# A change to a kernel

A Trainium2 kernel in raw Bass. Each change is traced through the code before it is run; then its result is given, and at the end why.

## The inputs

From the reference program:

~~~python
D_MODEL = 1024
BATCH = 1
SEQ = 512
DEPTH = 1
CHUNK = 64
Q_BLOCK = 128
POOL_WIDTH = D_MODEL // 2
POOL_WINDOWS = (2, 4, 8, 16)
N_POOL_GROUPS = len(POOL_WINDOWS)
POOL_GROUP = POOL_WIDTH // N_POOL_GROUPS
SB_HEAD_DIM = 64
SB_HEADS = (D_MODEL // 2) // SB_HEAD_DIM
SB_WIDTH = SB_HEADS * SB_HEAD_DIM
IN_WIDTH = POOL_WIDTH + 3 * SB_WIDTH
N_BRANCHES = 2
D_FF = 4 * D_MODEL
RMS_EPS = 1e-6
DEPTH_2 = 2
MIX_WIDTH = D_MODEL
MLA_HEADS = 8
MLA_NOPE_DIM = 64
MLA_ROPE_DIM = 32
MLA_V_DIM = 64
MLA_Q_LORA = 384
MLA_KV_LORA = 256
MLA_WIDTH = MLA_HEADS * MLA_V_DIM
ROPE_THETA = 10000.0
CONV_CH = MIX_WIDTH - MLA_WIDTH
CONV_GROUPS = 8
CONV_K = 31
IN_COLS = MLA_Q_LORA + MLA_KV_LORA + MLA_ROPE_DIM + 2 * CONV_CH
D_FF_2 = 2816
FFN_CONV_K = 3
EPS = 1e-6
_drawn_inputs = setup_inputs
def setup_inputs(seed=0):
    out = dict(first_inputs(seed))
    for name, value in second_inputs(seed + 1).items():
        if name != "x":
            out[name + "_2"] = value
    return out
def setup_inputs(seed=0):
    import zlib
    import numpy as np
    out = dict(_drawn_inputs(seed))
    spreads = {}
    factors = {'g_pre_mix': 2.958,
     'pool_scale': 4.649,
     'b_gate': 8.0,
     'g_post_mix': 3.762,
     'g_pre_mlp': 4.089,
     'g_post_mlp': 4.772,
     'g_mix_2': 8.0,
     'g_q_2': 8.0,
     'g_kv_2': 8.0,
     'b_dw_conv_2': 7.993,
     'g_conv_ln_2': 32.679,
     'b_conv_ln_2': 29.356,
     'g_ffn_2': 7.875,
     'b_dw_ffn_2': 8.0,
     'g_final_2': 7.784}
    for name, (base, spread) in spreads.items():
        noise = np.random.default_rng([zlib.crc32(name.encode()), seed]).standard_normal(out[name].shape)
        drawn = base * np.exp(spread * noise) if base else spread * noise
        out[name] = __import__('jax').numpy.asarray(drawn.astype(out[name].dtype))
    for name, factor in factors.items():
        out[name] = (out[name] * factor).astype(out[name].dtype)
    return out
~~~

## The kernel

This version passes the check below. Parts that the changes do not touch are left out, as marked.

~~~python
from contextlib import ExitStack
import concourse.bass as bass
from concourse import mybir
P = 128
D = 1024
S = 512
KT = D // P
FIRST_TURNED = 6
TT = S // P
# ... lines 10 to 15 stand in the diff
PAIRS = HALF // (2 * HEAD)
WINDOWS = (2, 4, 8, 16)
LEFT = 16
FF1 = 4096
F1T = FF1 // P
F1G = FF1 // CW
Q0 = (0, P, P, 3 * P)
L_OFF = (P + 6 * P, P + 3 * P, P, 0)
# ... lines 24 to 58 left out
C_PRE, C_PSC, C_BG, C_POST, C_PMLP, C_QMLP = 0, 8, 12, 28, 36, 44
N_ROWS1 = 52
L_MIX, L_GQ, L_GKV, L_BDW, L_GLN, L_BLN, L_FFN, L_BFF = 0, 8, 11, 13, 17, 21, 25, 33
L_LAST = 77
N_ROWS2 = L_LAST + len(LAST_TAPS) * (HALF // P)
L_TAP, L_FTAP = 128, 256
# ... lines 65 to 71 left out
N_OUT = N_PB1 + HT
N_UP = N_OUT + 2 * KT
# ... lines 74 to 142 left out
def two_blocks(nc, x, g_pre_mix, w_in, w_pool_mix, pool_scale, w_br_pool, w_br_sb, w_gate, b_gate,
# ... lines 144 to 146 left out
    with ExitStack() as ctx:
        def sb(name, shape, dt=F32):
            return ctx.enter_context(nc.sbuf_tensor(name, shape, dt))
        def sem(name):
            return ctx.enter_context(nc.semaphore(name))
# ... lines 152 to 168 left out
        x_t = sb("x_t", [P, KT, S])
        h_hi = sb("h_hi", [P, KT, S], F32R)
        h_lo = sb("h_lo", [P, KT, S], F32R)
        w_raw = sb("w_raw", [P, SLOTS, CW])
        w_hi = sb("w_hi", [P, SLOTS, CW], F32R)
        w_lo = sb("w_lo", [P, SLOTS, CW], F32R)
# ... lines 175 to 180 left out
        ones = sb("ones", [P, P])
        tri = sb("tri", [P, 2, P], F32R)
        cols1 = sb("cols1", [P, N_ROWS1])
# ... lines 184 to 189 left out
        sq = sb("sq", [P, 4, S])
        tri_f = sq[:, 3, 0:2 * P].rearrange("p (a n) -> p a n", a=2)
        ssum = sb("ssum", [P, S])
        var = sb("var", [P, S])
        rs0 = sb("rs0", [P, S])
        rs1 = sb("rs1", [P, S])
        rstd = sb("rstd", [P, 2, S])
        tok = sb("tok", [P, 8, TT])
        soft = sb("soft", [P, 4, 4])
        eps_col = sb("eps_col", [P, 1])
# ... lines 200 to 224 left out
        mixg = arena[:, 0:8, :]
        xinc = arena[:, 8:12, :]
        act1 = arena
        relu = sq
        x_sq = arena[:, 12:20, :]
# ... lines 230 to 255 left out
        trig_q = (arena[:, 4, :], rstd[:, 1, :])
# ... lines 257 to 259 left out
        pts = [arena[:, n, :] for n in range(4)] + [sq[:, n, :] for n in range(4)]
        kq_hi, kq_lo = ([[h[:, 2 * q + hd, :] for hd in range(2)] for q in range(2)] for h in (h_hi, h_lo))
        kk_hi, kk_lo = ([[h[:, 4 + 2 * q + hd, :] for hd in range(2)] for q in range(2)] for h in (h_hi, h_lo))
# ... lines 263 to 266 left out
        zp = arena_flat[:, 22 * S:22 * S + 4 * ZPAD].rearrange("p (j n) -> p j n", j=4)
        cz = arena[:, 27:31, :]
        y_out = arena[:, 8:16, :].rearrange("p (t a) n -> p t (a n)", t=TT)
        y_sq = arena[:, 18:26, :]
        gain_fin = arena[:, 30:32, :].rearrange("p a n -> p (a n)")
        bank_a = ctx.enter_context(nc.psum_tensor("bank_a", [P, 4, S], F32))
        bank_b = ctx.enter_context(nc.psum_tensor("bank_b", [P, 4, S], F32))
# ... lines 274 to 279 stand in the diff
        conv_banks = (bank_a[:, 0, :], bank_b[:, 3, :], bank_b[:, 1, :], bank_b[:, 1, :])
        def x_bank(f):
            return bank_a[:, f, :] if f < 4 else bank_b[:, f - 2, :] if f < FIRST_TURNED else bank_a[:, f - FIRST_TURNED, :]
        def q_bank(i, hd):
            return first_q_banks[hd] if i == 0 else next_q_banks[hd]
        def k_bank(i):
            return first_k_bank if i == 0 else next_k_bank
# ... lines 287 to 304 left out
        w_used = sem("w_used")
# ... lines 306 to 315 left out
        cols_out = sem("cols_out")
        sq_ready = sem("sq_ready")
        sq_added = sem("sq_added")
        stat_ready = sem("stat_ready")
        var_ready = sem("var_ready")
        ln_ready = sem("ln_ready")
        guess_ready = sem("guess_ready")
# ... lines 323 to 328 stand in the diff
        stage_round = sem("stage_round")
        stage_ready = sem("stage_ready")
        u_out = sem("u_out")
        v_out = sem("v_out")
        qk_out = sem("qk_out")
        vt_made = sem("vt_made")
        z_ready = sem("z_ready")
# ... lines 336 to 362 left out
        mix_out = sem("mix_out")
        xinc_ready = sem("xinc_ready")
        x_new = sem("x_new")
        x_new1 = sem("x_new1")
        xg_round = sem("xg_round")
        xg_ready = sem("xg_ready")
# ... lines 369 to 426 left out
        def _(sp_):
# ... lines 428 to 569 left out
            sp_.dma_start(gain_fin, g_final.rearrange("(a d) -> a d", a=1).broadcast_to((P, D))).then_inc(gain_land, 16)
# ... lines 571 to 577 left out
        def _(pool):
            steps = 0
            def made(ins):
# ... lines 581 to 599 left out
            def add_squares(count, before_sq, before_add, before_stat):
                for t in range(1, count):
                    pool.wait_ge(sq_ready, before_sq + t + 1)
                    if t == 1 and before_stat:
                        pool.wait_ge(stat_ready, before_stat)
                    if t > 1:
                        pool.wait_ge(sq_added, before_add + t - 1)
                    nc.gpsimd.tensor_tensor(ssum[:, :], sq[:, 0, :] if t == 1 else ssum[:, :], sq[:, t % 4, :],
                                            ALU.add).then_inc(sq_added, 1)
# ... lines 609 to 613 left out
            def pool_group(g):
# ... lines 615 to 620 left out
                src, d, turn = u_pad[:, g, :], 1, 0
                while d < w:
                    lo = LEFT - (w - 2 * d)
                    dst = wsum[:, turn % 2, :]
                    pstep(nc.gpsimd.tensor_tensor(dst[:, lo:LEFT + S], src[:, lo:LEFT + S], src[:, lo - d:LEFT + S - d],
                                                  ALU.add))
                    src, d, turn = dst, 2 * d, turn + 1
                pstep(nc.gpsimd.tensor_tensor(head16[:, 0:w], src[:, LEFT:LEFT + w], consts[:, 4:4 + w], ALU.mult))
                pstep(nc.gpsimd.tensor_tensor(pooled[:, g, 0:w], head16[:, 0:w], pooled[:, g, 0:w], ALU.subtract))
                dst = wsum[:, turn % 2, LEFT + w:LEFT + S]
                pstep(nc.gpsimd.tensor_scalar(dst, src[:, LEFT + w:LEFT + S], 1.0 / w, None, ALU.mult))
                nc.gpsimd.tensor_tensor(pooled[:, g, w:S], dst, pooled[:, g, w:S], ALU.subtract).then_inc(pool_ready, 1)
                pool.wait_ge(pool_ready, g + 1)
            pool.wait_ge(pos_land, 32)
            pool.wait_ge(pool_step, 1)
# ... lines 636 to 641 stand in the diff
                pool.wait_ge(sq_added, added0 + KT - 1)
                def diagonals(j):
                    for r in range(GROUPS):
                        if j > 0:
                            pool.wait_ge(diag_used, was[diag_used.name] + (j - 1) * GROUPS + r + 1)
                        c = L_TAP + r * (HALF // LANES) + j * SHIFTS
                        taps = cols_all[:, l, c:c + SHIFTS].unsqueeze(2).broadcast_to((P, SHIFTS, LANES))
# ... lines 649 to 652 left out
                add_squares(KVT, sq0 + KT, added0 + KT - 1, was["stat_ready"] + 1)
                add_squares(QT, sq0 + KT + KVT, added0 + KT + KVT - 2, was["stat_ready"] + 2)
# ... lines 655 to 657 left out
                pool.wait_ge(stat_ready, was["stat_ready"] + 4)
                add_squares(KT, sq0 + KT + KVT + QT + HT, added0 + KT + KVT + QT + HT - 4, was["stat_ready"] + 4)
        @block.scalar
        def _(act):
            def split1(n, i=0, per=0):
                s = n % SLOTS
                act.wait_ge(w_land[s], i * (16 * per // SLOTS) + landed1(n))
                if n >= SLOTS:
                    act.wait_ge(w_used, i * per + (n - SLOTS + 1))
                nc.scalar.activation(w_hi[:, s, :], w_raw[:, s, :], ACT.Copy).then_inc(w_round, 1)
            def rsqrt_guess(number):
                act.wait_ge(var_ready, number)
                nc.scalar.activation(rs0[:, :], var[:, :], ACT.Ln).then_inc(ln_ready, 1)
                act.wait_ge(ln_ready, number)
                nc.scalar.activation(rs1[:, :], rs0[:, :], ACT.Exp, scale=-0.5).then_inc(guess_ready, 1)
            def square(src, t, before_sq, before_add):
                if t >= 4:
                    act.wait_ge(sq_added, before_add + max(t - 4, 1))
                nc.scalar.activation(sq[:, t % 4, :], src, ACT.Square).then_inc(sq_ready, 1)
            def tokens_guess(number, c):
                act.wait_ge(tok_step, 5 * number + 2)
                nc.scalar.activation(tok[:, 3, c], tok[:, 2, c], ACT.Ln).then_inc(tok_guess, 1)
                act.wait_ge(tok_guess, 2 * number + 1)
                nc.scalar.activation(tok[:, 4, c], tok[:, 3, c], ACT.Exp, scale=-0.5).then_inc(tok_guess, 1)
# ... lines 682 to 688 left out
            def input_squares(t):
                act.wait_ge(x_land[t], 16)
                nc.scalar.activation(x_junk[t], x_in[t], ACT.Square, accum_out=tok[:, 0, t:t + 1]).then_inc(tok_sq, 1)
            def input_hi(f):
                act.wait_ge(xt_made, f + 1)
                nc.scalar.activation(h_hi[:, f, :], x_bank(f), ACT.Copy,
                                     scale=cols1[:, C_PRE + f:C_PRE + f + 1]).then_inc(h_round, 1)
            def input_copy(f):
                act.wait_ge(h_ready, f + 1)
                nc.scalar.activation(x_t[:, f, :], x_bank(f), ACT.Copy).then_inc(xt_out, 1)
# ... lines 699 to 711 left out
            nc.scalar.activation(tok[:, 3, :], tok[:, 2, :], ACT.Ln).then_inc(in_guess, 1)
            act.wait_ge(in_guess, 1)
            nc.scalar.activation(tok[:, 4, :], tok[:, 3, :], ACT.Exp, scale=-0.5).then_inc(in_guess, 1)
# ... lines 715 to 723 left out
            nc.scalar.activation(tri[:, :, :], tri_f, ACT.Copy).then_inc(tri_made, 1)
            def round_qk(i):
                for n, (dst, src) in enumerate(((q_hi[i % 2], q_f), (k_hi[i % 2], k_f))):
                    act.wait_ge(qk_out, 2 * i + n + 1)
                    nc.scalar.activation(dst, src, ACT.Copy).then_inc(stage_round, 1)
# ... lines 729 to 743 left out
            for g in range(STEPS + 1):
                m = g - 1
                ended = ended_in(g - 1) if g else [("uv", 0, 2)]
                if g == STEPS - 1:
                    act.wait_ge(pool_ready, HT)
                    for t in range(HT):
                        nc.scalar.activation(pool_hi[:, t, :], pooled[:, t, :], ACT.Copy).then_inc(pool_round, 1)
# ... lines 751 to 753 left out
                if g < STEPS:
# ... lines 755 to 758 left out
                    nc.scalar.activation(la[:, g % 2, 0:n], la[:, g % 2, 0:n], ACT.Exp, scale=-1.0).then_inc(soft_step, 1)
                    act.wait_ge(soft_step, 2 * g + 2)
                    nc.scalar.activation(la[:, g % 2, 0:n], la[:, g % 2, 0:n], ACT.Ln, bias=1.0).then_inc(soft_ready, 1)
                if g >= 1:
                    act.wait_ge(c_ready, m + 1)
                    nc.scalar.activation(at[:, m % 2, 0:z_size(m)], bank_a[:, m % 2, 0:z_size(m)], ACT.Exp).then_inc(attn_exp, 1)
                if g < STEPS:
                    off = L_OFF[3 - g % 4]
                    act.wait_ge(sp_step, 2 * g + 2)
                    nc.scalar.activation(l_hi[:, g // 4 % 2, off:off + n], sp[:, g % 2, 0:n], ACT.Copy).then_inc(l_round, 1)
                if g >= 1:
# ... lines 770 to 772 left out
                    nc.scalar.activation(at_hi[:, m % 2, 0:z_size(m)], at[:, m % 2, 0:z_size(m)], ACT.Copy).then_inc(attn_round, 1)
# ... lines 774 to 784 left out
            def round_o(t):
                act.wait_ge(o_out, 2 * t + 2)
                nc.scalar.activation(o_hi[:, t, :], o_f[:, t, :], ACT.Copy).then_inc(o_round, 1)
# ... lines 788 to 794 left out
            def sigmoid_gates(q):
                for t in range(4 * q, 4 * q + 4):
                    nc.scalar.activation(gates[:, t, :], gates[:, t, :], ACT.Sigmoid,
                                         bias=cols1[:, C_BG + t:C_BG + t + 1]).then_inc(gate_ready, 1)
            split1(N_SB0 + HT - 1)
            act.wait_ge(w_used, N_MIX + 1)
            for g in range(HT):
                nc.scalar.activation(h_hi[:, HT + g, :], bank_b[:, g, :], ACT.Copy,
                                     scale=cols1[:, C_PSC + g:C_PSC + g + 1]).then_inc(y_round, 1)
# ... lines 804 to 813 left out
            def merge_hi(half):
                for j in range(4):
                    act.wait_ge(merge_ready, 4 * half + j + 1)
                    nc.scalar.activation(h_hi[:, 4 * half + j, :], merged[:, j % 2, :], ACT.Copy).then_inc(merge_round, 1)
# ... lines 818 to 822 left out
            for k in range(HT):
                split1(N_OUT + k)
            act.wait_ge(w_used, N_PB1 + HT)
            merge_hi(1)
            for k in range(N_OUT + SLOTS, N_OUT + KT + SLOTS):
                split1(k)
            nc.scalar.preload_act_table_set(LN_EXP)
            def x_square(f):
                nc.scalar.activation(x_sq[:, f, :], x_t[:, f, :], ACT.Square).then_inc(sq_ready, 1)
# ... lines 832 to 838 stand in the diff
            def post_guess(number):
                act.wait_ge(stat_ready, number)
                if number == 1:
                    act.wait_ge(eps_set, 1)
                nc.scalar.activation(rs0[:, :], bank_a[:, 0, :], ACT.Ln, scale=1.0 / D, bias=eps_col[:, :]).then_inc(ln_ready, 1)
                act.wait_ge(ln_ready, number)
                nc.scalar.activation(rs1[:, :], rs0[:, :], ACT.Exp, scale=-0.5).then_inc(guess_ready, 1)
# ... lines 846 to 859 stand in the diff
            def up1_out(g, i=0, gper=0):
                set_ = sets[g % 2]
                act.wait_ge(w_used, i * (gper * KT) + (N_UP + g * KT + KT))
                for j in range(4):
                    t = 4 * g + j
                    if t >= 4:
                        act.wait_ge(a_ready, i * (4 * gper) + (t - 3))
                    nc.scalar.activation(relu[:, j, :], set_[:, j, :], ACT.Relu).then_inc(relu_out, 1)
                split1(N_UP + SLOTS + (1 + g) * KT, i, gper * KT)
                for j in range(4):
                    t = 4 * g + j
                    act.wait_ge(relu_out, i * (4 * gper) + (t + 1))
                    nc.scalar.activation(relu[:, j, :], relu[:, j, :], ACT.Square).then_inc(relu_sq, 1)
                for k in range(1, 4):
                    split1(N_UP + SLOTS + (1 + g) * KT + k, i, gper * KT)
            for k in range(4, KT):
                split1(N_UP + SLOTS + k)
# ... lines 877 to 883 left out
            def act_split(acts, k, first=0, i=0):
                act.wait_ge(a_ready, i * 4 + (first + k + 1))
                nc.scalar.activation(as_hi[:, k % 4, :], acts[:, i * 4 + k, :], ACT.Copy).then_inc(as_round, 1)
# ... lines 887 to 899 left out
            def split_layer(l, n, i=0, per=0):
                s, c = (first_chunk(l) + n) % SLOTS, width2(n)
                act.wait_ge(w_land[s], i * (16 * pieces2(n) * per // SLOTS) + landed2(l, n))
                act.wait_ge(w_used, i * per + (first_chunk(l) + n - SLOTS + 1))
                nc.scalar.activation(w_hi[:, s, 0:c], w_raw[:, s, 0:c], ACT.Copy).then_inc(w_round, 1)
# ... lines 905 to 911 left out
            for l in range(DEPTH2):
# ... lines 913 to 916 left out
                for f in range(KT):
                    if l == 0:
                        act.wait_ge(x_new1, KT + f + 1)
                    else:
                        act.wait_ge(x_new, was["x_new"] - KT + f + 1)
                    nc.scalar.activation(h_hi[:, f, :], x_t[:, f, :], ACT.Copy,
                                         scale=cols_all[:, l, L_MIX + f:L_MIX + f + 1]).then_inc(xg_round, 1)
# ... lines 924 to 972 left out
                def base(j):
# ... lines 974 to 976 left out
                    nc.scalar.activation(conv_part[j % 2], conv_banks[j], ACT.Identity,
                                         bias=cols_all[:, l, L_BDW + j:L_BDW + j + 1]).then_inc(conv_out, 1)
                act.wait_ge(w_used, was[w_used.name] + M_Q + KT)
                for t in range(QT):
                    nc.scalar.activation(lat_hi[:, t, :], bank_b[:, t, :], ACT.Copy,
                                         scale=cols_all[:, l, L_GQ + t:L_GQ + t + 1]).then_inc(lat_round, 1)
# ... lines 983 to 1015 left out
                for g in range(BLOCKS + TURN_LAG + 1):
                    i, m = g // (2 * TT), g % (2 * TT)
                    n = g - EXP_LAG
                    if 0 <= n < BLOCKS:
# ... lines 1020 to 1023 left out
                        nc.scalar.activation(prob[:, b, :], s_banks[n % 2], ACT.Exp,
                                             bias=soft[:, 1, b:b + 1], accum_out=soft[:, 2, b:b + 1]).then_inc(p_exp, 1)
# ... lines 1026 to 1061 left out
                for j in range(HT):
# ... lines 1063 to 1065 left out
                    nc.scalar.activation(un[:, j, :], conv[:, j, :], ACT.Silu, scale=cols_all[:, l, L_GLN + j:L_GLN + j + 1],
                                         bias=cols_all[:, l, L_BLN + j:L_BLN + j + 1]).then_inc(silu_ready, 1)
# ... lines 1068 to 1073 left out
                def input_hi(turn):
                    f = UP_ORDER[turn]
                    act.wait_ge(x_new, was["x_new"] + turn + 1)
                    nc.scalar.activation(h_hi[:, f, :], x_t[:, f, :], ACT.Copy,
                                         scale=cols_all[:, l, L_FFN + f:L_FFN + f + 1]).then_inc(xg_round, 1)
# ... lines 1079 to 1092 left out
                def mid_and_silu(g, i=0, gper=0):
                    if g:
                        act.wait_ge(a_ready, was[a_ready.name] + i * (2 * gper) + 2 * g)
                    for j in range(4):
                        tile = i * (2 * gper) + (2 * g + j % 2 + F2T * (j // 2))
                        act.wait_ge(z_out, was[z_out.name] + i * (4 * gper) + (4 * g + j + 1))
                        nc.scalar.activation(cz[:, j, :], zp[:, j, 1:1 + S], ACT.Identity,
                                             scale=cols_all[:, l, bass.ds(tile + (L_FTAP + 2 * F2T), 1)],
                                             bias=cols_all[:, l, bass.ds(tile + L_BFF, 1)]).then_inc(z_mid, 1)
# ... lines 1102 to 1147 left out
        def _(dve):
            def tt(out_, a, b, op):
                return nc.vector.tensor_tensor(out_, a, b, op)
            def stt(out_, a, s, b, op0, op1):
                return nc.vector.scalar_tensor_tensor(out=out_, in0=a, scalar=s, in1=b, op0=op0, op1=op1)
            def rest(out_, full, hi):
                return tt(out_, full, hi.bitcast(F32), ALU.subtract)
            def split_lo(n, c=CW, i=0, per=0):
                s = n % SLOTS
                dve.wait_ge(w_round, i * per + (n + 1))
                rest(w_lo[:, s, 0:c], w_raw[:, s, 0:c], w_hi[:, s, 0:c]).then_inc(w_split, 1)
            def rstd_of(number, bank, slot, width=D, beside=None):
                if beside is not None:
                    beside()
                    dve.wait_ge(ln_ready, number)
                dve.wait_ge(stat_ready, number)
                nc.vector.tensor_scalar(var[:, :], bank, 1.0 / width, EPS, ALU.mult, ALU.add).then_inc(var_ready, 1)
                dve.wait_ge(guess_ready, number)
                tt(rs0[:, :], rs1[:, :], rs1[:, :], ALU.mult).then_inc(newton, 1)
                dve.wait_ge(newton, 2 * number - 1)
                stt(rs0[:, :], rs0[:, :], -0.5, var[:, :], ALU.mult, ALU.mult).then_inc(newton, 1)
                dve.wait_ge(newton, 2 * number)
                stt(rstd[:, slot, :], rs0[:, :], 1.5, rs1[:, :], ALU.add, ALU.mult).then_inc(rstd_ready, 1)
# ... lines 1171 to 1182 left out
            def add_square(t, before_sq, before_add, before_stat, wide_ring=False):
                if t == 0:
                    return
                ring = x_sq if wide_ring else sq
                at_ = t if wide_ring else t % 4
                dve.wait_ge(sq_ready, before_sq + t + 1)
                if t == 1 and before_stat:
                    dve.wait_ge(stat_ready, before_stat)
                if t > 1:
                    dve.wait_ge(sq_added, before_add + t - 1)
                tt(ssum[:, :], ring[:, 0, :] if t == 1 else ssum[:, :], ring[:, at_, :], ALU.add).then_inc(sq_added, 1)
# ... lines 1194 to 1364 left out
            for g in range(HT):
                dve.wait_ge(y_round, g + 1)
                stt(h_lo[:, HT + g, :], bank_b[:, g, :], cols1[:, C_PSC + g:C_PSC + g + 1],
                    h_hi[:, HT + g, :].bitcast(F32), ALU.mult, ALU.subtract).then_inc(y_ready, 1)
# ... lines 1369 to 1378 left out
            def attention_gated(half):
                dve.wait_ge(w_used, (N_SB0, N_SB1)[half] + HT)
                for j in range(4):
                    dve.wait_ge(gate_ready, (0, 8)[half] + j + 1)
                    tt(t_sb[:, j, :], bank_a[:, j, :], gates[:, 8 + 4 * half + j, :], ALU.mult).then_inc(sb_out, 1)
            def merge(half):
                dve.wait_ge(w_used, (N_PB0, N_PB1)[half] + HT)
                for j in range(5):
                    if j < 4:
                        dve.wait_ge(gate_ready, (4, 12)[half] + j + 1)
                        tt(t_pb[:, j % 2, :], bank_b[:, j, :], gates[:, 4 * half + j, :], ALU.mult).then_inc(pb_out, 1)
                    if j >= 1:
                        dve.wait_ge(merge_round, 4 * half + j)
                        rest(h_lo[:, 4 * half + j - 1, :], merged[:, (j - 1) % 2, :],
                             h_hi[:, 4 * half + j - 1, :]).then_inc(merge_split, 1)
                    if j < 4:
                        dve.wait_ge(pb_out, 4 * half + j + 1)
                        dve.wait_ge(sb_out, 4 * half + j + 1)
                        tt(merged[:, j % 2, :], t_pb[:, j % 2, :], t_sb[:, j, :], ALU.add).then_inc(merge_ready, 1)
# ... lines 1398 to 1412 left out
            def post_out(f, col):
                nc.vector.tensor_scalar(mixg[:, f, :], bank_a[:, f, :], cols1[:, col + f:col + f + 1],
                                        None, ALU.mult).then_inc(mix_out, 1)
            def x_update(slot, turn, gains, col, squares, beside=None):
                def xinc_of(f):
                    if f < 4:
                        dve.wait_ge(mix_out, 4 * turn + f + 1)
                        tt(xinc[:, f % 4, :], mixg[:, f, :], rstd[:, slot, :], ALU.mult).then_inc(xinc_ready, 1)
                    else:
                        stt(xinc[:, f % 4, :], bank_b[:, f % 4, :], cols1[:, col + f:col + f + 1], rstd[:, slot, :],
                            ALU.mult, ALU.mult).then_inc(xinc_ready, 1)
                xinc_of(0)
                for f in range(KT):
                    dve.wait_ge(xinc_ready, turn * KT + f + 1)
                    tt(x_t[:, f, :], x_t[:, f, :], xinc[:, f % 4, :], ALU.add).then_inc(x_new1, 1)
                    if f + 1 < KT:
                        xinc_of(f + 1)
                    if 2 <= f < 4:
                        add_square(f - 1, *squares, True)
                    dve.wait_ge(xg_round, turn * KT + f + 1)
                    stt(h_lo[:, f, :], x_t[:, f, :], gains[:, f:f + 1],
                        h_hi[:, f, :].bitcast(F32), ALU.mult, ALU.subtract).then_inc(xg_ready, 1)
                    beside(f)
                for t in range(3, KT):
                    add_square(t, *squares, True)
            for f in range(4):
                dve.wait_ge(sq_ready, f + 1)
                add_square(f, 0, 0, 0)
# ... lines 1441 to 1456 stand in the diff
                    t = 4 * g + j
                    if j == 1:
                        split_lo(N_UP + SLOTS + (1 + g) * KT, CW, i, gper * KT)
                    dve.wait_ge(relu_sq, i * (4 * gper) + (t + 1))
                    tt(act1[:, i * (4 * gper) + t, :], relu[:, j, :], r2, ALU.mult).then_inc(a_ready, 1)
                for k in range(1, 4):
                    split_lo(N_UP + SLOTS + (1 + g) * KT + k, CW, i, gper * KT)
            for k in range(4, KT):
                split_lo(N_UP + SLOTS + k)
            rstd_of(2, bank_b[:, 3, :], 0)
            dve.wait_ge(rstd_ready, 2)
            tt(r2, rstd[:, 0, :], rstd[:, 0, :], ALU.mult).then_inc(r2_ready, 1)
# ... lines 1469 to 1503 left out
            dve.wait_ge(rstd_ready, 3)
# ... lines 1505 to 1513 left out
            for l in range(DEPTH2):
                was = before(l)
                m0, sq0, added0, norm0 = first_chunk(l), was["sq_ready"], was["sq_added"], was["var_ready"]
                def input_lo(f, number, col):
                    dve.wait_ge(xg_round, was["xg_round"] + number)
                    stt(h_lo[:, f, :], x_t[:, f, :], cols_all[:, l, col + f:col + f + 1], h_hi[:, f, :].bitcast(F32),
                        ALU.mult, ALU.subtract).then_inc(xg_ready, 1)
                def x_add(f, set_):
                    tt(x_t[:, f, :], x_t[:, f, :], set_[:, f % 4, :], ALU.add).then_inc(x_new, 1)
                if l > 0:
                    dve.wait_ge(w_used, m0 - 2)
                    for f in range(KT + 1):
                        if f == 4:
# ... lines 1527 to 1529 left out
                            dve.wait_ge(w_used, m0)
# ... lines 1531 to 1731 left out
                def ffn_tiles(g, i=0, gper=0):
# ... lines 1733 to 1738 left out
                    for tap, done in ((0, z_tap), (2, z_conv)):
                        for j in range(4):
# ... lines 1741 to 1743 left out
                            stt(cz[:, j, :], zp[:, j, tap:tap + S],
                                cols_all[:, l, bass.ds(tile + (L_FTAP + tap * 2 * F2T), 1)], cz[:, j, :],
                                ALU.mult, ALU.add).then_inc(done, 1)
# ... lines 1747 to 1757 left out
                dve.wait_ge(rstd_ready, norm0 + 5)
# ... lines 1759 to 1796 left out
        def _(pe):
            def use(n, i=0, per=0):
                pe.wait_ge(w_split, i * per + (n + 1))
                return n % SLOTS
            def mm3(out_, a_hi, a_lo, b_hi, b_lo, start, stop, loose=False):
                nc.tensor.matmul(out_, a_hi, b_hi, start=start, stop=False, skip_group_check=loose)
                nc.tensor.matmul(out_, a_hi, b_lo, start=False, stop=False, skip_group_check=loose)
                return nc.tensor.matmul(out_, a_lo, b_hi, start=False, stop=stop, skip_group_check=loose)
            def wide(set_, s, b_hi, b_lo, start, stop, tiles=4, late=None):
                order = list(range(tiles))
                if late is not None:
                    order.remove(late[0])
                    order.append(late[0])
                for j in order:
                    if late is not None and j == late[0]:
                        pe.wait_ge(late[1], late[2])
                    c = slice(j * P, j * P + P)
                    last = mm3(set_[:, j, :], w_hi[:, s, c], w_lo[:, s, c], b_hi, b_lo, start, stop)
                last.then_inc(w_used, 1)
            def total(bank, added):
                pe.wait_ge(sq_added, added)
                nc.tensor.matmul(bank, ones[:, :], ssum[:, :], start=True, stop=True).then_inc(stat_ready, 1)
            def total_squares(before_sq, before_add, before_mix, last_first):
                def of_sum(start):
                    pe.wait_ge(sq_added, before_add + KT - 2)
                    return nc.tensor.matmul(bank_a[:, 0, :], ones[:, :], ssum[:, :], start=start, stop=not start)
                def of_last(start):
                    pe.wait_ge(sq_ready, before_sq + KT)
                    return nc.tensor.matmul(bank_a[:, 0, :], ones[:, :], sq[:, 3, :], start=start, stop=not start)
                pe.wait_ge(mix_out, before_mix + 1)
                if last_first:
                    of_last(True)
                    of_sum(False).then_inc(stat_ready, 1)
# ... lines 1830 to 1835 stand in the diff
                    c = slice(j * P, j * P + P)
                    for k in range(2):
                        last = mm3(bank_b[:, j, :], w_hi[:, two[k], c], w_lo[:, two[k], c], b_hi[k], b_lo[k], False, k == 1)
                        if j == 3:
                            last.then_inc(w_used, 1)
                    if j < 3:
                        last.then_inc(post_made, 1)
# ... lines 1843 to 1858 left out
            def fill(n):
# ... lines 1860 to 1880 left out
                last.then_inc(w_used, 1)
# ... lines 1882 to 1921 left out
            for n in range(AHEAD - 1):
# ... lines 1923 to 1929 left out
                if n == 2:
                    pe.wait_ge(xt_out, 3)
                    pe.wait_ge(diag_in, TT)
                    nc.tensor.matmul(bank_a[:, 2, :], ones[:, :], rstd_diag, start=True, stop=True).then_inc(spread_in, 1)
# ... lines 1934 to 1955 left out
            last.then_inc(w_used, 1)
# ... lines 1957 to 1959 left out
            for k in range(HT):
# ... lines 1961 to 1975 left out
                wide(bank_a, s, o_hi[:, k, :], o_lo[:, k, :], k == 0, k == HT - 1,
                     late=(3, o_out, 2 * PAIRS) if k == 0 else None)
            pe.wait_ge(cols_out, 1 + 3 * DEPTH2)
            for k in range(HT):
                s = use(N_PB0 + k)
                wide(bank_b, s, h_hi[:, HT + k, :], h_lo[:, HT + k, :], k == 0, k == HT - 1)
            pe.wait_ge(sb_out, 4)
            for k in range(HT):
                s = use(N_SB1 + k)
                wide(bank_a, s, o_hi[:, k, :], o_lo[:, k, :], k == 0, k == HT - 1)
            pe.wait_ge(pb_out, 4)
            for k in range(HT):
                s = use(N_PB1 + k)
                wide(bank_b, s, h_hi[:, HT + k, :], h_lo[:, HT + k, :], k == 0, k == HT - 1)
            for half, branch_out in enumerate((sb_out, pb_out)):
                pe.wait_ge(branch_out, 8)
# ... lines 1992 to 2011 stand in the diff
                pe.wait_ge(relu_out, i * 8 + 4)
                up1(bank_a, 2, i, 2)
                pe.wait_ge(relu_out, i * 8 + 8)
            up1(bank_b, F1G - 1)
            def down_pair(n, p, first, last, as_before, i=0):
                for c in range(2 if last and n == N_DOWN else 4):
                    k, half = pair_of(c)
                    s = use(n + 4 * p + c, i, 8)
                    pe.wait_ge(as_ready, i * 4 + (as_before + 2 * p + k + 1))
                    wide(sets[half], s, as_hi[:, (2 * p + k) % 4, :], as_lo[:, (2 * p + k) % 4, :],
                         first and k == 0, last and k == 1)
                if last and n == N_DOWN:
                    last_two(N_END1 - 2, [as_hi[:, (2 * p + k) % 4, :] for k in range(2)], [as_lo[:, (2 * p + k) % 4, :] for k in range(2)])
            def down_all(n, pairs, as_before, out_of_set, emptied):
                pe.wait_ge(out_of_set, emptied)
                s = use(n)
# ... lines 2028 to 2046 left out
            def token_chunk(half, s, k):
                for t in range(TT):
                    last = token_tile(t, half, s, k)
                last.then_inc(w_used, 1)
# ... lines 2051 to 2087 left out
            for l in range(DEPTH2):
                was = before(l)
                m0, added0, norm0 = first_chunk(l), was["sq_added"], was["var_ready"]
                def project(set_, n0, tiles, late=None):
                    for k in range(KT):
                        s = use(m0 + n0 + k)
                        pe.wait_ge(xg_ready, was[xg_ready.name] + k + 1)
# ... lines 2095 to 2302 left out
~~~

## The check

Each version is built for the chip and then run in the instruction-level simulator with its race detector on. The run must end, and the outputs must be finite and agree with the reference within bounds. A version can fail by a data race, a semaphore race, a deadlock, NaN or inf, wrong values, a read of memory that it has not written, or a refusal by the build. The simulator fills memory that was never written with NaN and refuses most reads of bytes that still belong to an earlier tile. The race detector takes semaphore waits and drains, with what follows from them, as order. Queue order serves between TensorE's matmuls and transposes, except in the row-tile case below; on another engine it does not order a compute instruction's write after an earlier compute instruction's read, whatever the distance. It also counts as data races, when nothing orders them, two engines on one PSUM bank and 32-partition quadrant, reads included; two matmuls from different row tiles of one tiling mode into one bank and quadrant; and two Pool instructions in which different Q7 cores both read or both write the same 16 partitions, the cores being counted from each operand's start partition. A wait on an engine's compute instruction covers its earlier compute instructions. Most reads of SBUF or PSUM bytes last written under another tensor's name are refused, padding included.

## Change 1, to the kernel above

~~~diff
--- before.py
+++ after.py
@@ -10,6 +10,7 @@
 EPS = 1e-6
 SLOTS = 4
 CW = 512
+FRONT, BACK = slice(0, S // 2), slice(S // 2, S)
 HALF = D // 2
 HT = HALF // P
 HEAD = 64
@@ -274,6 +275,7 @@
         sets = (bank_a, bank_b)
         def y_bank(t, half):
             return sets[half][:, t, :]
+        mix_parts_b = bank_b[:, :, :].rearrange("p (h a) n -> p h (a n)", h=2).rearrange("p h (j n) -> p h j n", j=4)
         s_banks = (bank_a[:, 2, :], bank_a[:, 3, :])
         first_q_banks, first_k_bank = (bank_b[:, 1, :], bank_b[:, 2, :]), bank_b[:, 0, :]
         next_q_banks, next_k_bank = (bank_b[:, 3, :], bank_b[:, 2, :]), bank_b[:, 2, :]
@@ -323,6 +325,19 @@
         newton = sem("newton")
         rstd_ready = sem("rstd_ready")
         post_made = sem("post_made")
+        front_made = sem("front_made")
+        front_sq = sem("front_sq")
+        front_added = sem("front_added")
+        front_stat = sem("front_stat")
+        front_ln = sem("front_ln")
+        front_guess = sem("front_guess")
+        front_var = sem("front_var")
+        front_newton = sem("front_newton")
+        front_rstd = sem("front_rstd")
+        front_inc = sem("front_inc")
+        front_new = sem("front_new")
+        front_round = sem("front_round")
+        front_ready = sem("front_ready")
         eps_set = sem("eps_set")
         h_round = sem("h_round")
         h_ready = sem("h_ready")
@@ -636,6 +651,12 @@
             for g in range(HT):
                 pool.wait_ge(u_out, g + 1)
                 pool_group(g)
+            pool.wait_ge(stat_ready, 1)
+            for t in range(1, 4):
+                pool.wait_ge(sq_ready, KT + t + 1)
+                pool.wait_ge(sq_added, KT - 1 + t - 1)
+                nc.gpsimd.tensor_tensor(ssum[:, :], x_sq[:, 0, :] if t == 1 else ssum[:, :], x_sq[:, t, :],
+                                        ALU.add).then_inc(sq_added, 1)
             for l in range(DEPTH2):
                 was = before(l)
                 sq0, added0 = was["sq_ready"], was["sq_added"]
@@ -832,7 +853,7 @@
             def post_squares(tiles, number, last_chunk, before_sq, before_add):
                 for f in tiles:
                     if f >= 4 and f < KT - 1:
-                        act.wait_ge(post_made, 3 * number + f - 3)
+                        act.wait_ge(post_made, number + f - 3)
                     else:
                         act.wait_ge(w_used, last_chunk + 1)
                     square(sets[f // 4][:, f % 4, :], f, before_sq, before_add)
@@ -846,14 +867,47 @@
             post_squares(range(4), 0, N_OUT + KT - 1, 0, 0)
             for k in range(N_OUT + KT + SLOTS, N_UP + 2):
                 split1(k)
-            post_squares(range(4, KT), 0, N_UP - 1, 0, 0)
+            def stat_bank(c):
+                return bank_a[:, 0 if c == FRONT else 1, c]
+            def ln_of(c, made):
+                nc.scalar.activation(rs0[:, c], stat_bank(c), ACT.Ln, scale=1.0 / D, bias=eps_col[:, :]).then_inc(made, 1)
+            def guess_of(c, made):
+                nc.scalar.activation(rs1[:, c], rs0[:, c], ACT.Exp, scale=-0.5).then_inc(made, 1)
+            def var_of(c, made):
+                nc.scalar.activation(var[:, c], stat_bank(c), ACT.Identity, scale=1.0 / D, bias=eps_col[:, :]).then_inc(made, 1)
+            def round_new(f, c, new, made):
+                act.wait_ge(new, f + 1)
+                nc.scalar.activation(h_hi[:, f, c], x_t[:, f, c], ACT.Copy,
+                                     scale=cols1[:, C_PMLP + f:C_PMLP + f + 1]).then_inc(made, 1)
+            act.wait_ge(sq_added, 3)
+            for a in range(2):
+                act.wait_ge(front_made, a + 1)
+                nc.scalar.activation(sq[:, a, :], bank_b[:, a, :], ACT.Square).then_inc(front_sq, 1)
+            act.wait_ge(front_stat, 1)
+            act.wait_ge(eps_set, 1)
+            ln_of(FRONT, front_ln)
+            act.wait_ge(front_ln, 1)
+            guess_of(FRONT, front_guess)
+            var_of(FRONT, front_var)
+            act.wait_ge(post_made, 1)
+            nc.scalar.activation(sq[:, 2, :], bank_b[:, 2, :], ACT.Square).then_inc(sq_ready, 2)
+            act.wait_ge(w_used, N_UP)
+            nc.scalar.activation(sq[:, 3, :], bank_b[:, 3, :], ACT.Square).then_inc(sq_ready, 2)
+            round_new(0, FRONT, front_new, front_round)
+            act.wait_ge(stat_ready, 1)
+            ln_of(BACK, ln_ready)
+            act.wait_ge(ln_ready, 1)
+            guess_of(BACK, guess_ready)
+            var_of(BACK, var_ready)
+            round_new(1, FRONT, front_new, front_round)
             split1(N_UP + 2)
-            post_guess(1)
             split1(N_UP + 3)
-            for f in range(KT):
-                act.wait_ge(x_new1, f + 1)
-                nc.scalar.activation(h_hi[:, f, :], x_t[:, f, :], ACT.Copy,
-                                     scale=cols1[:, C_PMLP + f:C_PMLP + f + 1]).then_inc(xg_round, 1)
+            for f in range(2):
+                round_new(f, BACK, x_new1, xg_round)
+            for f in range(2):
+                x_square(f)
+            for f in range(2, KT):
+                round_new(f, slice(0, S), x_new1, xg_round)
                 if 3 <= f < KT - 1:
                     split1(N_UP + f + 1)
                 x_square(f)
@@ -1441,16 +1495,69 @@
                 post_out(f, C_POST)
             for n in range(N_OUT + KT + SLOTS, N_UP + 2):
                 split_lo(n)
-            for f in range(4, KT - 1):
-                add_square(f, 0, 0, 0)
-            rstd_of(1, bank_a[:, 0, :], 1, D, lambda: split_lo(N_UP + 2))
+            def add_front(f):
+                dve.wait_ge(front_sq, 1)
+                if f == 4:
+                    dve.wait_ge(sq_added, 3)
+                else:
+                    dve.wait_ge(front_added, f - 4)
+                tt(ssum[:, FRONT], ssum[:, FRONT], sq[:, 0, FRONT if f == 4 else BACK], ALU.add).then_inc(front_added, 1)
+            def inc_new(f, c, made):
+                if f < 4:
+                    tt(xinc[:, f % 4, c], mixg[:, f, c], rstd[:, 1, c], ALU.mult).then_inc(made, 1)
+                else:
+                    stt(xinc[:, f % 4, :].rearrange("p (h n) -> p h n", h=2), mix_parts_b[:, :, f - 4, :],
+                        cols1[:, C_POST + f:C_POST + f + 1], rstd[:, 1, :].rearrange("p (h n) -> p h n", h=2),
+                        ALU.mult, ALU.mult).then_inc(made, 1)
+            def add_new(f, c, inc, made):
+                dve.wait_ge(inc, f + 1)
+                tt(x_t[:, f, c], x_t[:, f, c], xinc[:, f % 4, c], ALU.add).then_inc(made, 1)
+            def lo_new(f, c, rounded, made):
+                dve.wait_ge(rounded, f + 1)
+                stt(h_lo[:, f, c], x_t[:, f, c], cols1[:, C_PMLP + f:C_PMLP + f + 1],
+                    h_hi[:, f, c].bitcast(F32), ALU.mult, ALU.subtract).then_inc(made, 1)
+            for f in range(4, 6):
+                add_front(f)
+            dve.wait_ge(front_guess, 1)
+            tt(rs0[:, FRONT], rs1[:, FRONT], rs1[:, FRONT], ALU.mult).then_inc(front_newton, 1)
+            dve.wait_ge(front_newton, 1)
+            dve.wait_ge(front_var, 1)
+            stt(rs0[:, FRONT], rs0[:, FRONT], -0.5, var[:, FRONT], ALU.mult, ALU.mult).then_inc(front_newton, 1)
+            dve.wait_ge(front_newton, 2)
+            stt(rstd[:, 1, FRONT], rs0[:, FRONT], 1.5, rs1[:, FRONT], ALU.add, ALU.mult).then_inc(front_rstd, 1)
+            dve.wait_ge(mix_out, 4)
+            dve.wait_ge(front_rstd, 1)
+            inc_new(0, FRONT, front_inc)
+            add_new(0, FRONT, front_inc, front_new)
+            inc_new(1, FRONT, front_inc)
+            lo_new(0, FRONT, front_round, front_ready)
+            add_new(1, FRONT, front_inc, front_new)
+            dve.wait_ge(guess_ready, 1)
+            tt(rs0[:, BACK], rs1[:, BACK], rs1[:, BACK], ALU.mult).then_inc(newton, 1)
+            dve.wait_ge(newton, 1)
+            dve.wait_ge(var_ready, 1)
+            stt(rs0[:, BACK], rs0[:, BACK], -0.5, var[:, BACK], ALU.mult, ALU.mult).then_inc(newton, 1)
+            lo_new(1, FRONT, front_round, front_ready)
+            dve.wait_ge(newton, 2)
+            stt(rstd[:, 1, BACK], rs0[:, BACK], 1.5, rs1[:, BACK], ALU.add, ALU.mult).then_inc(rstd_ready, 1)
             dve.wait_ge(rstd_ready, 1)
-            def up_split(e):
-                if e == 1:
-                    split_lo(N_UP + 3)
-                elif 3 <= e < KT - 1:
-                    split_lo(N_UP + e + 1)
-            x_update(1, 0, cols1[:, C_PMLP:C_PMLP + KT], C_POST, (KT, KT - 1, 1), up_split)
+            inc_new(0, BACK, xinc_ready)
+            add_new(0, BACK, xinc_ready, x_new1)
+            inc_new(1, BACK, xinc_ready)
+            lo_new(0, BACK, xg_round, xg_ready)
+            add_new(1, BACK, xinc_ready, x_new1)
+            inc_new(2, slice(0, S), xinc_ready)
+            lo_new(1, BACK, xg_round, xg_ready)
+            split_lo(N_UP + 2)
+            for f in range(2, KT):
+                add_new(f, slice(0, S), xinc_ready, x_new1)
+                if f + 1 < KT:
+                    inc_new(f + 1, slice(0, S), xinc_ready)
+                lo_new(f, slice(0, S), xg_round, xg_ready)
+                if f < KT - 1:
+                    split_lo(N_UP + f + 1)
+            for t in range(4, KT):
+                add_square(t, KT, KT - 1, 1, True)
             r2 = rstd[:, 1, :]
             def up1_act(g, i=0, gper=0):
                 for j in range(4):
@@ -1830,6 +1937,54 @@
                 else:
                     of_sum(True).then_inc(sq_added, 1)
                     of_last(False).then_inc(stat_ready, 1)
+            def up_part(s, k, c):
+                for j in (0, 2, 3, 1):
+                    if k == 0 and j == 1 and c == FRONT:
+                        pe.wait_ge(ln_ready, 1)
+                        pe.wait_ge(var_ready, 1)
+                    r = slice(j * P, j * P + P)
+                    last = mm3(bank_a[:, j, c], w_hi[:, s, r], w_lo[:, s, r], h_hi[:, k, c], h_lo[:, k, c], k == 0 and c == FRONT,
+                               k == KT - 1, True)
+                return last
+            def mix_part(chunks, j, c):
+                r = slice(j * P, j * P + P)
+                for k in chunks:
+                    s = (N_OUT + KT + k) % SLOTS
+                    last = mm3(mix_parts_b[:, 0 if c == FRONT else 1, j, :], w_hi[:, s, r], w_lo[:, s, r], h_hi[:, k, c], h_lo[:, k, c],
+                               k == 0 and j % 2 == 0, k == KT - 1, True)
+                    if k >= KT - 2 and j == 3 and c == BACK:
+                        last.then_inc(w_used, 1)
+                return last
+            def mix_end():
+                def of_squares(src, c, start, stop):
+                    return nc.tensor.matmul(bank_a[:, 0 if c == FRONT else 1, c], ones[:, :], src, start=start, stop=stop)
+                two = range(KT - 2, KT)
+                use(N_UP - 1)
+                mix_part(two, 0, FRONT)
+                mix_part(two, 1, FRONT).then_inc(front_made, 1)
+                mix_part(two, 2, FRONT)
+                mix_part(two, 3, FRONT).then_inc(front_made, 1)
+                mix_part(two, 0, BACK)
+                pe.wait_ge(mix_out, 1)
+                pe.wait_ge(front_added, 2)
+                of_squares(ssum[:, FRONT], FRONT, True, False)
+                pe.wait_ge(front_sq, 2)
+                of_squares(sq[:, 1, FRONT], FRONT, False, False)
+                of_squares(sq[:, 1, BACK], FRONT, False, True).then_inc(front_stat, 1)
+                mix_part(two, 1, BACK).then_inc(post_made, 1)
+                mix_part(two, 2, BACK)
+                mix_part(two, 3, BACK)
+                pe.wait_ge(mix_out, 2)
+                pe.wait_ge(sq_added, 3)
+                of_squares(ssum[:, BACK], BACK, True, False)
+                for a in range(2):
+                    pe.wait_ge(sq_ready, 6 + 2 * a)
+                    for c in (FRONT, BACK):
+                        last = of_squares(sq[:, 2 + a, c], BACK, False, a == 1 and c == BACK)
+                        if a == 1 and c == BACK:
+                            last.then_inc(stat_ready, 1)
+                        else:
+                            last.then_inc(sq_added, 1)
             def last_two(n, b_hi, b_lo):
                 two = [use(n), use(n + 1)]
                 for j in range(4):
@@ -1992,20 +2147,38 @@
                 for k in range(KT - 2 * half):
                     s = use(N_OUT + half * KT + k)
                     pe.wait_ge(merge_split, k + 1)
-                    wide(sets[half], s, h_hi[:, k, :], h_lo[:, k, :], k == 0, k == KT - 1)
-            last_two(N_UP - 2, [h_hi[:, k, :] for k in (KT - 2, KT - 1)],
-                     [h_lo[:, k, :] for k in (KT - 2, KT - 1)])
-            total_squares(0, 0, 0, False)
+                    if half == 0:
+                        wide(bank_a, s, h_hi[:, k, :], h_lo[:, k, :], k == 0, k == KT - 1)
+                    else:
+                        for j in range(4):
+                            mix_part([k], j, FRONT)
+                        for j in range(4):
+                            last = mix_part([k], j, BACK)
+                        last.then_inc(w_used, 1)
+            mix_end()
+            def up1_parts():
+                use(N_UP + 1)
+                pe.wait_ge(mix_out, 4)
+                pe.wait_ge(front_ln, 1)
+                pe.wait_ge(front_var, 1)
+                for k in range(2):
+                    pe.wait_ge(front_ready, k + 1)
+                    up_part((N_UP + k) % SLOTS, k, FRONT)
+                for k in range(2):
+                    pe.wait_ge(xg_ready, k + 1)
+                    up_part((N_UP + k) % SLOTS, k, BACK).then_inc(w_used, 1)
+                for k in range(2, KT):
+                    s = use(N_UP + k)
+                    pe.wait_ge(xg_ready, k + 1)
+                    up_part(s, k, FRONT)
+                    up_part(s, k, BACK).then_inc(w_used, 1)
             def up1(set_, g, i=0, gper=0, late=None):
                 for k in range(KT):
                     s = use(N_UP + g * KT + k, i, gper * KT)
                     if g == 0:
                         pe.wait_ge(xg_ready, k + 1)
                     wide(set_, s, h_hi[:, k, :], h_lo[:, k, :], k == 0, k == KT - 1, late=late if k == 0 else None)
-            pe.wait_ge(var_ready, 1)
-            pe.wait_ge(ln_ready, 1)
-            pe.wait_ge(mix_out, 4)
-            up1(bank_a, 0)
+            up1_parts()
             total(bank_b[:, 3, :], 2 * (KT - 1))
             with pe.Fori(0, F1G // 2 - 1) as i:
                 up1(bank_b, 1, i, 2, (3, var_ready, 2))
~~~

### Trace

**Step 1. Hunks.**
- `FRONT, BACK = slice(0, 256), slice(256, 512)`.
- `mix_parts_b`: view of `bank_b`, `[p, h, j, 256]`; half h, tile j lies in bank 2h + j//2, columns (j%2)*256.
- Thirteen new `front_*` semaphores.
- Pool: three adds over `x_sq` into `ssum`, waiting on `stat_ready`, `sq_ready`, `sq_added`.
- `post_squares`: wait becomes `number + f - 3`.
- ACT: the first norm's squares, guess and variance, and the rounding, split into halves.
- DVE: `add_front`, `inc_new`, `add_new`, `lo_new` replace `add_square` 4..6, `rstd_of(1)` and `x_update(.., 0, ..)`; last squares are added from t = 4.
- PE: `up_part`, `mix_part`, `mix_end` added; `last_two`, `total_squares(0, 0, 0, False)` and `up1(bank_a, 0)` replaced on the first pass.

**Step 2. Layout and accumulate bits of `mix_part`.** Front tiles 4 and 5 share bank_b 0, 6 and 7 bank 1; back halves use banks 2 and 3. Could the second tile of a bank lose its sum? `start` is `k == 0 and j % 2 == 0`. For k = 0, j = 0 clears the bank's bits; j = 1 with start false finds clear bits and overwrites. From k = 1 on nothing starts, so both accumulate. The Trainium skill's PSUM page allows exactly this: first flag only on the first matmul in the bank, disjoint columns. Closed.

**Step 3. `up_part` bits.** `start` is `k == 0 and c == FRONT`. The FRONT start clears all 512 columns' bits, including any left by `of_squares` in bank_a 1 BACK. k = 1 FRONT adds; k = 0 BACK then overwrites on clear bits and k = 1 BACK adds. Sound.

**Step 4. Bank conflicts around the statistics.** `of_squares` for FRONT writes bank_a 0 after `mix_out >= 1`; for BACK bank_a 1 after `mix_out >= 2`. ACT reads bank 0 after `front_stat`, while PE works in bank_b 2, 3 and bank_a 1. ACT squares bank_b 0 after `front_made` 1, bank_b 1 after 2, bank_b 2 after `post_made` 1 and bank_b 3 after `w_used >= N_UP`; PE has finished each. `up1_parts` rewrites bank_a 0 after `front_ln` and `front_var`, and j = 1 comes last, behind `ln_ready` and `var_ready`. These lines order the pairs.

**Step 5. The front sum.** `ssum` after three `add_square` calls holds tiles 0..3. `add_front(4)` adds `sq[:, 0, FRONT]` (tile 4) and `add_front(5)` adds `sq[:, 0, BACK]` (tile 5's front half). PE adds `sq[:, 1, FRONT]` and `sq[:, 1, BACK]`, tiles 6 and 7. Eight tiles in all. For BACK, `ssum[:, BACK]` holds tiles 0..3 and `sq` 2 and 3 hold the back halves of 4..7. Values agree. ACT overwrites `sq` only after `sq_added >= 3`, when all four slots have been read.

**Step 6. `sq_ready`.** Tiles 0..3 give 4; two increments of 2 give 6 and 8. PE waits 6 and 8. Second-norm squares run 9..16; Pool waits 10, 11, 12. Correct. The Trainium skill says compute semaphores step by 1, which leaves an increment of 2 slightly open at the build; nothing printed refuses it.

**Step 7. `post_made`.** The first pass now gives one increment, `mix_part(two, 1, BACK)`. The later `last_two` gives three, 2..4. With number = 1, f = 4..6 waits 2, 3, 4. Matches.

**Step 8. `sq_added`, incremented by several engines.** Before the change: adds t = 1..3, then 4..6, is 6, and `of_sum(True).then_inc(sq_added, 1)` makes 7 = KT - 1, the base of the second norm.

After the change:
- DVE `add_square(f, 0, 0, 0)` for f = 1, 2, 3: value 3 (f = 0 returns).
- `add_front` increments `front_added`, not `sq_added`.
- `of_squares(ssum[:, BACK], BACK, True, False)` carries no increment.
- a = 0, FRONT: value 4. a = 0, BACK: value 5. a = 1, FRONT: value 6. a = 1, BACK: takes the `stat_ready` branch.

The total is 6. Does anything else raise it before the next wait? Pool's next act is `pool.wait_ge(sq_added, KT - 1 + t - 1)`, which for t = 1 is 7. DVE's next `sq_added` producer is `add_square(4, KT, KT - 1, 1, True)`, which waits `7 + 3 = 10`. PE's next statement after `up1_parts()` is `total(bank_b[:, 3, :], 2 * (KT - 1))`, waiting 14. ACT does not increment it. The total before this norm was 0, since the old `of_sum` waited for `before_add + KT - 2` = 6 with exactly six adds.

So Pool holds at 6 < 7, DVE holds at 10, PE holds at 14. No printed instruction can supply the seventh increment: a cyclic wait on every schedule.

**Step 9. Could something fail before that point?** Progress up to it: ACT's `round_new(0, FRONT)` waits `front_new` 1, which DVE gives after `front_rstd`; `stat_ready` 1 needs `sq_ready` 8, raised by ACT before `round_new(0, FRONT)`. PE's `ln_ready` wait needs ACT to pass `front_new` 1, which needs only `front_guess` and `front_var`. No earlier cycle.

Overwrites: `h_hi[:, 0, FRONT]` is written after `w_used >= N_UP`, so the output matmuls are done. `h_lo` follows through `front_round`. `xinc[:, 0]` is rewritten at f = 4, after `lo_new(0, ..)` waited on ACT rounds that waited on the adds reading it. Slot N_UP + 4 is split at f = 3 behind `w_used` N_UP + 1, given by k = 0 BACK. `rs0`, `rs1` and `var` halves are fenced by the guess and var semaphores.

The `inc_new` operand for f >= 4 is one PSUM input of shape [P, 2, 256] against SBUF `rstd` in the same shape: legal, as only one tensor comes from PSUM. Bank_b is complete by `stat_ready`, which `guess_ready` follows.

**Step 10. Weighing.** The layout, bits, banks and half-wise fences hold. The certain fault is the count: the matmul over `ssum[:, BACK]` adds nothing to `sq_added`, leaving 6 where Pool's first `x_sq` add demands 7. No possible race was found ahead of it. The forecast is a hang, with Pool, DVE and PE all waiting on `sq_added`.

Verdict before the run: it deadlocks (chance of passing: 4 in 100).

### Result

The version deadlocked.

~~~text
DeadlockException: Deadlock detected!
simulate(): machine quiescent with 17 timeline(s) still parked — deadlock:
  Core 0: PL waits for DVE, DVE waits for PL.
  The program has branches, so an instruction said to be still to come may never run.
  Core 0: PL is stuck at I-1275 (TensorTensor, kernel.py:658): sq_added (Sem137) is 6 and must be >= 7. DVE I-5856 (TensorTen
~~~

## Trying a fix

Step 8 found this fault. Pool's I-1275 at kernel.py:658, waiting for sq_added (Sem137) >= 7 with 6 present, is the first x_sq add. DVE's entry, cut at I-5856, fits the wait for 10 there. The missing increment belongs on of_squares over ssum[:, BACK], in the old of_sum's place.

~~~diff
--- before.py
+++ after.py
@@ -1977,5 +1977,5 @@
                 pe.wait_ge(mix_out, 2)
                 pe.wait_ge(sq_added, 3)
-                of_squares(ssum[:, BACK], BACK, True, False)
+                of_squares(ssum[:, BACK], BACK, True, False).then_inc(sq_added, 1)
                 for a in range(2):
                     pe.wait_ge(sq_ready, 6 + 2 * a)
~~~

PE now raises sq_added by four, from 3 to 7; Pool reaches 10, DVE 14, so total(bank_b[:, 3, :], 14) can run. The new increment follows PE's own wait for 3, so it races with neither ACT's nor DVE's wait for 3, and Pool still waits for stat_ready before rewriting ssum. Later bases keep their old values. The remaining risk is a fault in the half-wise code or left-out lines that the hang hid. Chance of passing: 83 in 100.

The patched version passed the check.

The run confirms that one `.then_inc(sq_added, 1)` lets every wait be met, with no race or wrong value behind the hang; the patched version was not run on a chip. The patch cures the fault: PE supplies the missing seventh count. It adds no wait and gives up no part of the half-wise change.

## Why change 1 failed

The deciding rule is counting in the code: a wait on a cumulative semaphore can be met only if the increments that do not depend on it reach its number. Before the change, `of_sum(True).then_inc(sq_added, 1)` supplied the seventh count, which brought the semaphore from 6 to the next norm's base of 7. A chip would be harmed too (not run): the Trainium skill's page on debugging hangs names unsatisfiable semaphore waits as a usual cause of hangs.

The trace in hindsight. Step 8 decided it, and it holds.

Step 6 left a doubt whether an increment of 2 on `sq_ready` is accepted by the build. The simulator ran, so the build took it; the patched version keeps it too. The run of the patched version showed no second fault, and the bank, accumulate-bit and slot arguments of steps 2 to 5 and 9 are consistent with it, since those lines stand there with no change but the added increment.

To carry over. When a change replaces code that raised a cumulative semaphore, recount every increment that remains, from all engines, against the constant in the next wait; here one matmul without its increment left 6 where the next stage's base was 7.
